# A change to a kernel

A Trainium2 kernel in Tile. Each change is traced through the code before it is run; then its result is given, and at the end why.

## The inputs

From the reference program:

~~~python
D_MODEL = 1024
BATCH = 1
SEQ = 256
DEPTH = 2
N_A_LAYERS = DEPTH // 2
N_B_LAYERS = DEPTH - N_A_LAYERS
DN_HEADS = 8
DN_HEAD_K = 128
DN_HEAD_V = 128
DN_CONV = 4
DN_CHUNK = 64
DN_KEY_WIDTH = DN_HEADS * DN_HEAD_K
DN_VAL_WIDTH = DN_HEADS * DN_HEAD_V
DN_QKV_WIDTH = 2 * DN_KEY_WIDTH + DN_VAL_WIDTH
DN_IN_WIDTH = DN_QKV_WIDTH + DN_VAL_WIDTH + 2 * DN_HEADS
NSA_HEADS = 16
NSA_KV_GROUPS = 4
NSA_HEAD_DIM = 64
NSA_REP = NSA_HEADS // NSA_KV_GROUPS
NSA_WIDTH = NSA_HEADS * NSA_HEAD_DIM
N_BRANCH = 3
CMP_BLOCK = 32
CMP_STRIDE = 16
CMP_HIDDEN = 128
SEL_BLOCK = 64
SEL_TOPK = 16
WINDOW = 512
Q_BLOCK = 128
FORCED_SCORE = 1.0e4
NSA_IN_WIDTH = NSA_WIDTH + N_BRANCH * NSA_WIDTH + N_BRANCH * NSA_HEADS
SHARED_KV_WIDTH = N_BRANCH * 2 * NSA_KV_GROUPS * NSA_HEAD_DIM
ROPE_THETA = 10000.0
NORM_EPS = 1e-6
DEEPNORM_ALPHA = (2.0 * DEPTH) ** 0.25
DEEPNORM_BETA = (8.0 * DEPTH) ** -0.25
kernel_name = 'yoco_gdn_nsa_deepnorm_hybrid'
~~~

The reference program's inputs, by name, type and shape:

~~~text
x: float32 [1, 256, 1024]
a_w_in: float32 [1, 1024, 4112]
a_conv_w: float32 [1, 4, 3072]
a_a_log: float32 [1, 8]
a_dt_bias: float32 [1, 8]
a_norm_w: float32 [1, 128]
a_w_out: float32 [1, 1024, 1024]
a_ln_w: float32 [1, 1024]
a_ln_b: float32 [1, 1024]
s_w_kv: float32 [1024, 1536]
s_pe_k: float32 [32, 64]
s_pe_v: float32 [32, 64]
s_w1_k: float32 [32, 64, 128]
s_w2_k: float32 [128, 64]
s_w1_v: float32 [32, 64, 128]
s_w2_v: float32 [128, 64]
b_w_in: float32 [1, 1024, 4144]
b_w_out: float32 [1, 1024, 1024]
b_ln_w: float32 [1, 1024]
b_ln_b: float32 [1, 1024]
~~~

## The kernel

This version passes the check below. Parts that the changes do not touch are left out, as marked.

~~~python
import math
from contextlib import ExitStack
import numpy as np
import concourse.bass as bass
import concourse.tile as tile
from concourse import mybir
from concourse._compat import with_exitstack
F32 = mybir.dt.float32
F32R = mybir.dt.float32r
BF16 = mybir.dt.bfloat16
AF = mybir.ActivationFunctionType
ALU = mybir.AluOpType
AX = mybir.AxisListType
PSUM = bass.MemoryType.PSUM
P = 128
T = 256
D = 1024
NH = 8
SQRT2 = float((2.0 * 2) ** 0.25)
EPS = 1e-6
UNIT = 129 * 128
NRAW, NSPL, AHEAD, NPOOL, NWARM, FILL0 = 3, 8, 4, 320, 10, 8
NEG = -1e30
C_ID, C_TRI, C_SUF, C_M16, C_BLK, NCON_A = 0, 128, 256, 384, 512, 520
C_CM0, C_CM1, C_ROW, C_BD, C_ROPE, C_KC, NCON_B = 0, 272, 544, 548, 552, 1064, 1192
def make_consts():
    c = np.zeros((P, NCON_A), np.float32)
    p = np.arange(P)[:, None]
    f = np.arange(P)[None, :]
    c[:, C_ID:C_ID + P] = p == f
    c[:, C_TRI:C_TRI + P] = p <= f
# ... lines 32 to 46 left out
    def tab(pos):
        ang = pos.astype(np.float32)[:, None] * inv[None, :]
        co, si = np.cos(ang).astype(np.float32), np.sin(ang).astype(np.float32)
        return np.concatenate([co, co], 1), np.concatenate([-si, si], 1)
# ... lines 51 to 57 left out
    for i, a in enumerate((co, si)):
        a = np.concatenate([a.T, a.T], 0)
        c[:, C_KC + i * 64:C_KC + (i + 1) * 64] = np.tile(a, (1, 4))
    return ca, c
@with_exitstack
def trunk(ctx: ExitStack, tc: tile.TileContext, I: dict, out: bass.AP, dbg=None):
    nc = tc.nc
    V, S, G, PE = nc.vector, nc.scalar, nc.gpsimd, nc.tensor
    cp = ctx.enter_context(tc.tile_pool(name="cp", bufs=1))
    ring = ctx.enter_context(tc.tile_pool(name="ring", bufs=4))
    xp_ = ctx.enter_context(tc.tile_pool(name="xp", bufs=1))
    sm = ctx.enter_context(tc.tile_pool(name="sm", bufs=2))
    dr = ctx.enter_context(tc.tile_pool(name="dr", bufs=1, space=bass.MemoryType.DRAM))
    ph = ExitStack()
    pj = ph.enter_context(tc.tile_pool(name="pj", bufs=3, space=PSUM))
    pg = ph.enter_context(tc.tile_pool(name="pg", bufs=5, space=PSUM))
    b8 = ph.enter_context(tc.tile_pool(name="b8", bufs=7))
    b4 = ph.enter_context(tc.tile_pool(name="b4", bufs=3))
    wk = ph.enter_context(tc.tile_pool(name="wk", bufs=3))
    def big(name, shape, dt=F32):
        return b8.tile(shape, dt, tag="b8", name=name)
    def xtile(tag, name, dt=F32R, shape=(P, 8, T)):
        return xp_.tile(list(shape), dt, tag=tag, name=name)
    def bank(name):
        return pg.tile([P, 512], F32, tag="pg", name=name)
    def pjb(name):
        return pj.tile([P, 512], F32, tag="pj", name=name)
    def dump(name, ap):
        if dbg is not None and name in dbg:
            nc.sync.dma_start(dbg[name], ap)
    order = ([("wqkv", i) for i in range(24)] + [("wz", i) for i in range(8)] +
             [("wo", i) for i in range(8)] + [("skv", i) for i in range(4, 12)] +
             [("skv", i) for i in range(0, 4)] + [("bq", i) for i in range(4)] +
             [("w1", i) for i in range(4)] + [("bq", i) for i in range(4, 8)] +
             [("bz", i) for i in range(24)] + [("bo", i) for i in range(8)])
    index = {k: i for i, k in enumerate(order)}
    raws, splits = {}, {}
    state = {"l": 0, "s": 0}
    def load_to(n):
        while state["l"] < min(n, len(order)):
            k = order[state["l"]]
            t = ring.tile([P, 1024], F32, tag="raw", name=f"raw_{k[0]}_{k[1]}", bufs=NRAW)
            nc.sync.dma_start(t, I[k[0]][k[1]])
            raws[k] = t
            state["l"] += 1
    def split_to(n):
        while state["s"] < min(n, len(order)):
            load_to(state["s"] + NRAW)
            k = order[state["s"]]
            state["s"] += 1
            if k[0] == "w1":
                continue
            r = raws[k]
            h = ring.tile([P, 1024], F32R, tag="whi", name=f"hi_{k[0]}_{k[1]}", bufs=NSPL)
            l = ring.tile([P, 1024], F32R, tag="wlo", name=f"lo_{k[0]}_{k[1]}", bufs=NSPL)
            S.copy(h, r)
            for e, c in ((G, slice(0, NPOOL)), (V, slice(NPOOL, 1024))):
                e.tensor_tensor(l[:, c], r[:, c], h[:, c].bitcast(F32), op=ALU.subtract)
            splits[k] = (h, l)
    def get(k):
        split_to(index[k] + AHEAD)
        return raws[k] if k[0] == "w1" else splits[k]
    def fm_part(ps, k, half, ah, al_):
        wh, wl = get(k)
        wh = wh.rearrange("p (k f) -> p k f", k=8)
        wl = wl.rearrange("p (k f) -> p k f", k=8)
        for kt in range(4 * half, 4 * half + 4):
            PE.matmul(ps[:, 0:T], wh[:, kt, :], ah[:, kt, :], start=kt == 0, stop=False)
            PE.matmul(ps[:, 0:T], wh[:, kt, :], al_[:, kt, :], start=False, stop=False)
            PE.matmul(ps[:, 0:T], wl[:, kt, :], ah[:, kt, :], start=False, stop=kt == 7)
    def proj_fm(k, ah, al_, name):
        ps = pjb(name)
        for half in range(2):
            fm_part(ps, k, half, ah, al_)
        return ps
    def tm_part(ps, k, part, t, ah, al_):
        wh, wl = get(k)
        wh = wh.rearrange("p (k f) -> p k f", k=2)
        wl = wl.rearrange("p (k f) -> p k f", k=2)
        tt = slice(t * P, (t + 1) * P)
        for k4 in range(2):
            kt = part * 2 + k4
            PE.matmul(ps, ah[:, kt, tt], wh[:, k4, :], start=kt == 0, stop=False)
            PE.matmul(ps, al_[:, kt, tt], wh[:, k4, :], start=False, stop=False)
            PE.matmul(ps, ah[:, kt, tt], wl[:, k4, :], start=False, stop=kt == 7)
    fills = []
    def fill(n):
        for _ in range(n):
            if fills:
                fills.pop(0)()
    def add_tm(w, c, ts_, ah, al_, done):
        pst = {}
        def unit(part, t):
            if part == 0:
                pst[t] = pjb(f"p{w}{c}{t}")
            tm_part(pst[t], (w, 4 * c + part), part, t, ah, al_)
            if part == 3:
                done(c, t, pst[t])
        for part in range(4):
            for t in ts_:
                fills.append(lambda part=part, t=t: unit(part, t))
    xT = xtile("x1", "xT", F32)
    wba = cp.tile([P, 8, 16], F32, name="wba")
    nc.scalar.dma_start(wba, I["wba"])
# ... lines 162 to 164 left out
    al = cp.tile([P, 2, NH], F32, name="al")
    nc.scalar.dma_start(al, I["al"].partition_broadcast(P))
    con = cp.tile([P, NCON_A], F32, name="con")
    nc.gpsimd.dma_start(con, I["ca"])
    cw = cp.tile([P, 24, 4], F32, name="cw")
    nc.gpsimd.dma_start(cw, I["cw"])
    load_to(2)
    nw = cp.tile([P, 1], F32, name="nw")
    nc.gpsimd.dma_start(nw, I["nw"])
    ident = con[:, C_ID:C_ID + P]
    tri = con[:, C_TRI:C_TRI + P]
    ones = cp.tile([P, 1], F32, name="ones")
    V.memset(ones, 1.0)
    mhalf = cp.tile([P, 16], F32, name="mhalf")
    G.memset(mhalf, -0.5)
    phalf = cp.tile([P, 16], F32, name="phalf")
    G.memset(phalf, 0.5)
    xh = xtile("xh", "xh")
    xl = xtile("xl", "xl")
    for q in range(4):
        c = slice(2 * q, 2 * q + 2)
        S.copy(xh[:, c, :], xT[:, c, :])
        V.tensor_tensor(xl[:, c, :], xT[:, c, :], xh[:, c, :].bitcast(F32), op=ALU.subtract)
    gps = bank("gps")
    warm = wk.tile([P, 512], BF16, tag="dg", name="warm", bufs=2)
    V.memset(warm, 0.0)
    wps = pjb("warm")
    for _ in range(NWARM):
        PE.matmul(wps, warm[:, 0:P], warm, start=True, stop=True)
    for kt in range(8):
        PE.matmul(gps[0:16, T:2 * T], wba[:, kt, :], xT[:, kt, :], start=kt == 0, stop=kt == 7)
    split_to(2)
    ba = wk.tile([16, T], F32, tag="sq", name="ba", bufs=2)
    V.tensor_copy(ba, gps[0:16, T:2 * T])
    for t in range(2):
        PE.transpose(gps[:, t * 16:(t + 1) * 16], ba[:, t * P:(t + 1) * P], ident[0:16, 0:16])
    lg = gps[:, 0:32].rearrange("p (t a h) -> p t a h", t=2, a=2)
    ea = cp.tile([P, NH], F32, name="ea")
    S.activation(ea, al[:, 0, :], AF.Exp)
    beta = cp.tile([P, 2, NH], F32, name="beta")
# ... lines 205 to 207 left out
    s_ = cp.tile([P, 2, NH], F32, name="s_")
    V.tensor_tensor(s_, lg[:, :, 1, :], al[:, 1:2, :].to_broadcast([P, 2, NH]), op=ALU.add)
    na = cp.tile([P, 2, NH], F32, name="na")
    V.tensor_scalar(na, s_, -1.0, None, op0=ALU.mult)
    V.tensor_tensor(na, na, s_, op=ALU.min)
    e_ = cp.tile([P, 2, NH], F32, name="e_")
    S.activation(e_, na, AF.Exp)
    y_ = cp.tile([P, 2, NH], F32, name="y_")
    V.tensor_scalar_add(y_, e_, 2.0)
    V.reciprocal(y_, y_)
    V.tensor_tensor(y_, y_, e_, op=ALU.mult)
    y2 = cp.tile([P, 2, NH], F32, name="y2")
    V.tensor_tensor(y2, y_, y_, op=ALU.mult)
    po = cp.tile([P, 2, NH], F32, name="po")
    V.tensor_scalar(po, y2, 1.0 / 17.0, None, op0=ALU.mult)
    for k in (15, 13, 11, 9, 7, 5, 3):
        V.scalar_tensor_tensor(po, po, 1.0 / k, y2, op0=ALU.add, op1=ALU.mult)
    V.scalar_tensor_tensor(po, po, 1.0, y_, op0=ALU.add, op1=ALU.mult)
    V.tensor_scalar(s_, s_, 0.0, None, op0=ALU.max)
    V.scalar_tensor_tensor(po, po, 2.0, s_, op0=ALU.mult, op1=ALU.add)
    g = cp.tile([P, 2, NH], F32, name="g")
    for t in range(2):
# ... lines 230 to 233 left out
    gc = cp.tile([P, 24], F32, name="gc")
    def decay():
# ... lines 236 to 238 left out
        for q in range(2):
            hs = slice(4 * q, 4 * q + 4)
            rows = [bank(f"gr{q}{t}") for t in range(2)]
            for t in range(2):
                for h in range(4):
                    u = t * NH + 4 * q + h
                    PE.transpose(rows[t][:, h * P:(h + 1) * P], gc[:, u:u + 1].to_broadcast([P, P]), ident)
            r3 = [r.rearrange("p (h i) -> p h i", h=4) for r in rows]
            def col(o):
                return gc[:, o + 4 * q:o + 4 * q + 4, None].to_broadcast([P, 4, P])
            V.tensor_tensor(E1[:, hs, 0:P], r3[0], col(0), op=ALU.subtract)
            V.tensor_tensor(E1[:, hs, P:T], r3[1], col(16), op=ALU.add)
            V.tensor_tensor(E2[:, hs, :], r3[1], col(8), op=ALU.subtract)
            for e in (E1[:, hs, 0:P], E2[:, hs, :]):
                G.affine_select(e, e, pattern=[[0, 4], [1, P]], base=0, channel_multiplier=-1,
                                compare_op=ALU.is_ge, fill=NEG)
        for q in range(2):
            hs = slice(4 * q, 4 * q + 4)
# ... lines 257 to 259 left out
    E2 = b4.tile([P, NH, P], F32, tag="b4", name="E2")
    def conv_silu(ps, hd, dst=None):
        y = wk.tile([P, T], F32, tag="cv", name=f"cv{hd}", bufs=6)
        xs = wk.tile([P, T], F32, tag="xs", name=f"xs{hd}", bufs=3)
        S.copy(xs, ps[:, 0:T])
        S.activation(y, ps[:, 0:T], AF.Copy, scale=cw[:, hd, 3:4])
        for i in (2, 1, 0):
            s = 3 - i
            V.scalar_tensor_tensor(y[:, s:], xs[:, 0:T - s], cw[:, hd, i:i + 1], y[:, s:],
                                   op0=ALU.mult, op1=ALU.add)
        S.activation(y if dst is None else dst, y, AF.Silu)
        return y
    kf = big("kf", [P, NH, T])
    MT1 = big("MT1", [P, NH, T])
    MT2 = b4.tile([P, NH, P], F32, tag="b4", name="MT2")
    AT1, AT2 = E1, E2
    ssk = cp.tile([P, NH, 2], F32, name="ssk")
    sb = cp.tile([P, NH, 2], F32, name="sb")
    nk = cp.tile([P, NH, 2], F32, name="nk")
    scrM = dr.tile([2 * NH * UNIT], F32, name="scrM")
    scrX = dr.tile([2, P, 256], F32, name="scrX")
    def diag_ap(t):
        return bass.AP(tensor=t.tensor, offset=t.offset, ap=[[16 * 128 + 16, 128], [128, 16], [1, 16]])
    def post_k(h):
# ... lines 284 to 286 left out
        for t in range(2):
            dg = wk.tile([P, P], F32, tag="dg", name=f"dg{h}{t}", bufs=2)
            V.tensor_tensor_reduce(out=dg, in0=kk[:, t * T:t * T + P], in1=ident, scale=1.0, scalar=0.0,
                                   op0=ALU.mult, op1=ALU.add, accum_out=ssk[:, h, t:t + 1])
        V.tensor_scalar_add(ssk[:, h, :], ssk[:, h, :], EPS)
        G.tensor_tensor(nk[:, h, :], ssk[:, h, :], phalf[:, 0:2], op=ALU.pow)
# ... lines 293 to 297 left out
        if h % 4 == 3:
            for t in range(2):
                src = MT1[:, h - 3:h + 1, 0:P] if t == 0 else MT2[:, h - 3:h + 1, :]
                d = bass.AP(tensor=scrM.tensor, offset=scrM.offset + (t * NH + h - 3) * UNIT,
                            ap=[[128, 128], [UNIT, 4], [1, 128]])
# ... lines 303 to 305 left out
    def post_v(h):
        vt = bank(f"vt{h}")
        for t in range(2):
            PE.transpose(vt[:, t * P:(t + 1) * P], vfs[h][:, t * P:(t + 1) * P], ident)
        for t in range(2):
            S.activation(Vt[:, t, h, :], vt[:, t * P:(t + 1) * P], AF.Copy, scale=nk[:, h, t:t + 1])
    for h in range(NH):
        ps = proj_fm(("wqkv", 2 * h), xh, xl, f"pv{h}")
# ... lines 314 to 318 left out
        ps = proj_fm(("wqkv", 2 * h + 1), xh, xl, f"pk{h}")
# ... lines 320 to 322 left out
    ya = wk.tile([P, 2, 16, 16], F32, tag="Y", name="ya", bufs=4)
    yb = wk.tile([P, 2, 16, 16], F32, tag="Y", name="yb", bufs=4)
# ... lines 325 to 328 left out
    Xc = wk.tile([P, 2, 16, 16], F32, tag="Y", name="Xc", bufs=4)
    X = [None, None]
# ... lines 331 to 349 left out
    def inv_expand(t):
        X[t] = big(f"X{t}", [P, 2, NH, P])
        for m in range(2):
            xo = X[t][:, m].rearrange("p u (b i) -> p u b i", b=8)
            V.tensor_tensor(xo, Xc[:, m, t * 8:(t + 1) * 8, None, :].to_broadcast([P, 8, 8, 16]),
                            blk[:, None, :, None].to_broadcast([P, 8, 8, 16]), op=ALU.mult)
        Ms[t] = b4.tile([P, NH, P], F32, tag="b4", name=f"Ms{t}")
        G.tensor_tensor(Ms[t], MT1[:, :, 0:P] if t == 0 else MT2, m16, op=ALU.mult)
    def inv_y16(t, q):
        yp = bank(f"yp{t}{q}")
        for h in range(4):
            PE.matmul(yp[:, h * P:(h + 1) * P], Ms[t][:, 4 * q + h, :], X[t][:, 0, 4 * q + h, :],
                      start=True, stop=True)
        Ys[t, q] = wk.tile([P, 4, P], F32, tag="Y", name=f"Y{t}{q}", bufs=4)
        S.copy(Ys[t, q].rearrange("p a b -> p (a b)"), yp)
    def inv_x16(t, q):
        Y = Ys[t, q]
        x1p = bank(f"x1p{t}{q}")
        x2p = bank(f"x2p{t}{q}")
        for h in range(4):
            PE.matmul(x1p[:, h * P:(h + 1) * P], X[t][:, 1, 4 * q + h, :], Y[:, h, :], start=True, stop=True)
            PE.matmul(x2p[:, h * P:(h + 1) * P], Y[:, h, :], X[t][:, 1, 4 * q + h, :], start=True, stop=True)
        for m, pp in ((0, x1p), (1, x2p)):
            xx = X[t][:, m, 4 * q:4 * q + 4, :].rearrange("p a b -> p (a b)")
            V.tensor_tensor(xx, xx, pp, op=ALU.subtract)
    def inv_y32(t):
        yp = bank(f"y32{t}")
        for h in range(NH):
            for b in range(2):
                l_, h_ = slice(64 * b, 64 * b + 32), slice(64 * b + 32, 64 * b + 64)
                M_ = MT1[l_, h, h_] if t == 0 else MT2[l_, h, h_]
                PE.matmul(yp[h_, h * 32:(h + 1) * 32], M_, X[t][l_, 0, h, l_], start=True, stop=True)
        Ys[t, 2] = wk.tile([P, NH, 32], F32, tag="Y", name=f"Y32{t}", bufs=4)
        for b in range(2):
            h_ = slice(64 * b + 32, 64 * b + 64)
            S.copy(Ys[t, 2][h_].rearrange("p a b -> p (a b)"), yp[h_, 0:256])
    def inv_x32(t):
        Y = Ys[t, 2]
# ... lines 388 to 398 left out
    def inv_y64(t):
        yp = bank(f"y64{t}")
        for h in range(NH):
            M_ = MT1[lo, h, hi] if t == 0 else MT2[lo, h, hi]
            PE.matmul(yp[hi, h * 64:(h + 1) * 64], M_, X[t][lo, 0, h, lo], start=True, stop=True)
        Ys[t, 3] = wk.tile([P, NH, 64], F32, tag="Y", name=f"Y64{t}", bufs=4)
        S.copy(Ys[t, 3][hi].rearrange("p a b -> p (a b)"), yp[hi, :])
    def inv_x64(t):
        xp = bank(f"x64{t}")
        for h in range(NH):
            PE.matmul(xp[lo, h * 64:(h + 1) * 64], Ys[t, 3][hi, h, :], X[t][hi, 1, h, hi], start=True, stop=True)
        V.tensor_scalar(X[t][lo, 1, :, hi], xp[lo, :].rearrange("p (a b) -> p a b", a=8), -1.0, None, op0=ALU.mult)
    sqp = cps
    qfs = {}
    def post_q(h):
        qf = qfs[h]
        sq = wk.tile([P, T], F32, tag="sq", name=f"sq{h}", bufs=2)
        S.activation(sq, qf, AF.Square)
        qk = bank(f"qk{h}")
        PE.matmul(qk[:, 0:T], kf[:, h, 0:P], qf, start=True, stop=True)
        PE.matmul(qk[:, T:T + P], kf[:, h, P:T], qf[:, P:T], start=True, stop=True)
        for t in range(2):
            PE.matmul(sqp[:, 32 + t * 8 + h:33 + t * 8 + h], sq[:, t * P:(t + 1) * P], ones, start=True, stop=True)
        V.scalar_tensor_tensor(AT1[:, h, :], qk[:, 0:T], sb[:, h, 0:1], E1[:, h, :], op0=ALU.mult, op1=ALU.mult)
        V.scalar_tensor_tensor(AT2[:, h, :], qk[:, T:T + P], sb[:, h, 1:2], E2[:, h, :],
                               op0=ALU.mult, op1=ALU.mult)
# ... lines 425 to 430 left out
        ps = proj_fm(("wqkv", 16 + h), xh, xl, f"pq{h}")
# ... lines 432 to 443 left out
    def z_done(c, t, ps):
        S.activation(zs[:, t, c * 512:(c + 1) * 512], ps, AF.Silu)
    for c in range(2):
        add_tm("wz", c, (0, 1), xh, xl, z_done)
    lnp = {}
    def load_ln(nm, t):
        lnp[nm] = t
        nc.gpsimd.dma_start(t, I[nm].partition_broadcast(P))
    Z1 = Vt
    ops = {}
    def s_z1(q):
        zp = bank(f"z1p{q}")
        for h in range(4):
            PE.matmul(zp[:, h * P:(h + 1) * P], X[0][:, 1, 4 * q + h, :], Vt[:, 0, 4 * q + h, :],
                      start=True, stop=True)
        S.copy(Z1[:, 0, 4 * q:4 * q + 4, :].rearrange("p a b -> p (a b)"), zp)
    def s_lp(q):
        lp = bank(f"lp{q}")
        for h in range(4):
            PE.matmul(lp[:, h * P:(h + 1) * P], MT1[:, 4 * q + h, P:T], Z1[:, 0, 4 * q + h, :], start=True, stop=True)
        v2 = Vt[:, 1, 4 * q:4 * q + 4, :].rearrange("p a b -> p (a b)")
        V.tensor_tensor(v2, v2, lp, op=ALU.subtract)
    def s_z2(q):
        zp = bank(f"z2p{q}")
        for h in range(4):
            PE.matmul(zp[:, h * P:(h + 1) * P], X[1][:, 1, 4 * q + h, :], Vt[:, 1, 4 * q + h, :],
                      start=True, stop=True)
        S.copy(Z1[:, 1, 4 * q:4 * q + 4, :].rearrange("p a b -> p (a b)"), zp)
    def s_o1(q):
        op = ops[0, q] = bank(f"o1{q}")
        for h in range(4):
            PE.matmul(op[:, h * P:(h + 1) * P], AT1[:, 4 * q + h, 0:P], Z1[:, 0, 4 * q + h, :], start=True, stop=True)
    def s_o2(q):
        op = ops[1, q] = bank(f"o2{q}")
        for h in range(4):
            c = slice(h * P, (h + 1) * P)
            PE.matmul(op[:, c], AT1[:, 4 * q + h, P:T], Z1[:, 0, 4 * q + h, :], start=True, stop=False)
            PE.matmul(op[:, c], AT2[:, 4 * q + h, :], Z1[:, 1, 4 * q + h, :], start=False, stop=True)
    rr, ogs = {}, {}
    epsq = cp.tile([P, 2, NH], F32, name="epsq")
    def rms(t, q):
        sq = wk.tile([P, 4, P], F32, tag="Y", name=f"osq{t}{q}", bufs=4)
        S.activation(sq.rearrange("p a b -> p (a b)"), ops[t, q], AF.Square)
        ms = sm.tile([P, 4], F32, tag="ms", name=f"ms{t}{q}")
        V.tensor_reduce(ms, sq, axis=AX.X, op=ALU.add)
        V.scalar_tensor_tensor(ms, ms, 1.0 / 128, epsq[:, t, 4 * q:4 * q + 4], op0=ALU.mult, op1=ALU.add)
        rr[t, q] = sm.tile([P, 4], F32, tag="r", name=f"r{t}{q}", bufs=4)
        G.tensor_tensor(rr[t, q], ms, mhalf[:, 0:4], op=ALU.pow)
    def gate(t, q):
        og = ogs[t, q] = wk.tile([P, 4, P], F32, tag="Y", name=f"og{t}{q}", bufs=4)
        for h in range(4):
            c = (4 * q + h) * P
            V.scalar_tensor_tensor(og[:, h, :], ops[t, q][:, h * P:(h + 1) * P], rr[t, q][:, h:h + 1],
                                   zs[:, t, c:c + P], op0=ALU.mult, op1=ALU.mult)
    def out_t(t, q):
        tp = bank(f"otp{t}{q}")
        for h in range(4):
            PE.transpose(tp[:, h * P:(h + 1) * P], ogs[t, q][:, h, :], ident)
        oh = oTh[:, 4 * q:4 * q + 4, t * P:(t + 1) * P]
        tp3 = tp.rearrange("p (a b) -> p a b", a=4)
        S.activation(oh, tp3, AF.Copy, scale=nw)
        V.scalar_tensor_tensor(oTl[:, 4 * q:4 * q + 4, t * P:(t + 1) * P], tp3, nw, oh.bitcast(F32),
                               op0=ALU.mult, op1=ALU.subtract)
    fill(1)
    post_q(NH - 1)
    V.tensor_scalar(epsq, sqp[:, 32:48].rearrange("p (t h) -> p t h", t=2), EPS, EPS * 128,
                    op0=ALU.add, op1=ALU.mult)
    inv_x64(0)
    inv_y64(1)
    fill(1)
    s_z1(0)
    s_z1(1)
    inv_x64(1)
    fill(1)
    s_lp(0)
    s_lp(1)
    s_o1(0)
    fill(2)
    s_z2(0)
    s_z2(1)
    rms(0, 0)
    fill(2)
    s_o2(0)
    rms(1, 0)
    fill(2)
    gate(0, 0)
    gate(1, 0)
    s_o1(1)
    rms(0, 1)
    fill(2)
    oTh = big("oTh", [P, 8, T], F32R)
    oTl = big("oTl", [P, 8, T], F32R)
    out_t(0, 0)
    s_o2(1)
    rms(1, 1)
    fill(2)
    out_t(1, 0)
    fill(4)
    xt_ = big("xtok", [P, 2, D])
    nc.scalar.dma_start(xt_, I["xtok"])
    lna = big("lna", [P, 2, D])
    load_ln("alw", lna[:, 0, :])
    load_ln("alb", lna[:, 1, :])
    gate(0, 1)
    gate(1, 1)
    dump("Z", Z1)
    def residual_ln(pst, xin, t, w, b, dst):
        st = sm.tile([P, 2, 6], F32, tag="st", name=f"st_{w}{t}")
        for c in range(2):
            cc = slice(c * 512, (c + 1) * 512)
            V.scalar_tensor_tensor(dst[:, cc], xin[:, cc], SQRT2, pst[c], op0=ALU.mult, op1=ALU.add)
            V.bn_stats(st[:, c, :], dst[:, cc])
        mv = sm.tile([P, 2], F32, tag="mv", name=f"mv_{w}{t}")
        V.bn_aggr(mv, st.rearrange("p a b -> p (a b)"))
        V.tensor_scalar_add(mv[:, 1:2], mv[:, 1:2], EPS)
        G.tensor_tensor(mv[:, 1:2], mv[:, 1:2], mhalf[:, 0:1], op=ALU.pow)
        for c in range(2):
            cc = slice(c * 512, (c + 1) * 512)
            V.scalar_tensor_tensor(dst[:, cc], dst[:, cc], mv[:, 0:1], lnp[w][:, cc], op0=ALU.subtract, op1=ALU.mult)
            V.scalar_tensor_tensor(dst[:, cc], dst[:, cc], mv[:, 1:2], lnp[b][:, cc], op0=ALU.mult, op1=ALU.add)
    def transpose_split(src, t, q, dh, dl, nb):
        tp = nb(f"tp_{dh.name}{t}{q}")
        for h in range(4):
            PE.transpose(tp[:, h * P:(h + 1) * P], src(4 * q + h), ident)
        tp3 = tp[:, 0:512].rearrange("p (a b) -> p a b", a=4)
        oh = dh[:, 4 * q:4 * q + 4, t * P:(t + 1) * P]
        S.copy(oh, tp3)
        V.tensor_tensor(dl[:, 4 * q:4 * q + 4, t * P:(t + 1) * P], tp3, oh.bitcast(F32), op=ALU.subtract)
    x1 = xtile("x1", "x1", F32, (P, 2, D))
    x1h = xtile("xh", "x1h")
    x1l = xtile("xl", "x1l")
    po_ = {}
    def o_done(c, t, ps):
        po_[t, c] = ps
        if c == 1:
            residual_ln([po_[t, 0], po_[t, 1]], xt_[:, t, :], t, "alw", "alb", x1[:, t, :])
    for t in range(2):
        for c in range(2):
            add_tm("wo", c, (t,), oTh, oTl, o_done)
    fill(2)
    out_t(0, 1)
    out_t(1, 1)
    fill(2)
    fill(12)
    for q in range(2):
        transpose_split(lambda k: x1[:, 0, k * P:(k + 1) * P], 0, q, x1h, x1l, bank)
    dump("x1", x1)
    ph.close()
    ph = ctx.enter_context(ExitStack())
    pj = ph.enter_context(tc.tile_pool(name="pjb", bufs=2, space=PSUM))
    ps_ = ph.enter_context(tc.tile_pool(name="ps", bufs=2, space=PSUM))
    pt_ = ph.enter_context(tc.tile_pool(name="pt", bufs=1, space=PSUM))
    b8 = ph.enter_context(tc.tile_pool(name="b8b", bufs=2))
    wk = ph.enter_context(tc.tile_pool(name="wkb", bufs=2))
    cb = wk.tile([P, NCON_B], F32, name="cb", bufs=1)
    nc.gpsimd.dma_start(cb, I["cb"])
    w2 = wk.tile([P, 320], F32, name="w2", bufs=1)
    nc.gpsimd.dma_start(w2, I["w2"])
    wg = wk.tile([P, 8, P], F32, tag="zz0", name="wg", bufs=1)
    G.memset(wg[:, :, 48:P], 0.0)
    nc.gpsimd.dma_start(wg[:, :, 0:48], I["bg"])
    def sbank(name):
        return ps_.tile([P, 2, 512], F32, tag="s", name=name)
    def tbank(name):
        return pt_.tile([P, 512], F32, tag="t", name=name)
    def obank(name):
        return pt_.tile([P, 512], F32, tag="o", name=name)
    def rope(src, n, t, which, name):
# ... lines 612 to 614 left out
        A = wk.tile([P, n, 64], F32, tag="ra", name=f"ra{name}", bufs=6)
        B = wk.tile([P, n, 64], F32, tag="ra", name=f"rb{name}", bufs=6)
        V.tensor_tensor(A, s3, co[:, None, :].to_broadcast([P, n, 64]), op=ALU.mult)
        V.tensor_tensor(B[:, :, 0:32], s3[:, :, 32:64], si[:, None, 0:32].to_broadcast([P, n, 32]), op=ALU.mult)
        V.tensor_tensor(B[:, :, 32:64], s3[:, :, 0:32], si[:, None, 32:64].to_broadcast([P, n, 32]), op=ALU.mult)
        G.tensor_tensor(A, A, B, op=ALU.add)
        res = []
        for q in range(n // 4):
            HL = wk.tile([P, 4, 2, 64], F32R, tag="hl", name=f"hl{name}{q}", bufs=3)
            a4 = A[:, 4 * q:4 * q + 4, :]
            S.copy(HL[:, :, 0, :], a4)
            V.tensor_tensor(HL[:, :, 1, :], a4, HL[:, :, 0, :].bitcast(F32), op=ALU.subtract)
            res.append(HL.rearrange("p a b d -> p a (b d)").bitcast(F32))
        return res
    kh = wk.tile([P, 4, 528], F32R, name="kh", bufs=1)
    kl = wk.tile([P, 4, 528], F32R, name="kl", bufs=1)
    vt_ = wk.tile([P, 2, 2, 4, 65], F32, name="vtok", bufs=1)
# ... lines 632 to 635 left out
    def kv_done(c, t, ps):
        kind = c - 1
        S.copy(vt_[:, kind, t, :, 0:64], ps[:, 256:512].rearrange("p (a d) -> p a d", d=64))
        HL, = rope(ps[:, 0:256], 4, t, 2, f"k{kind}{t}")
        kq.append((kind, t, HL))
    def k_post():
        kind, t, HL = kq.pop(0)
        tp = tbank(f"ktp{kind}{t}")
        for g_ in range(4):
            PE.transpose(tp[:, g_ * P:(g_ + 1) * P], HL[:, g_, :], ident)
        tp3 = tp.rearrange("p (a b) -> p a b", a=4)
        c0 = t * 272 + kind * P
        c = slice(c0, c0 + P)
        S.copy(kh[0:64, :, c], tp3[0:64])
        V.tensor_copy(kh[64:128, :, c], tp3[0:64])
        S.copy(kl[0:64, :, c], tp3[64:128])
        V.tensor_copy(kl[64:128, :, c], tp3[64:128])
    for t in range(2):
        for c in (1, 2):
            add_tm("skv", c, (t,), x1h, x1l, kv_done)
    fill(6)
    for q in range(2):
        transpose_split(lambda k: x1[:, 1, k * P:(k + 1) * P], 1, q, x1h, x1l, tbank if q else obank)
    k_post()
    fill(4)
    k_post()
    fill(4)
    k_post()
    fill(2)
    C2 = wk.tile([P, 2, 8, 5, 16], F32, tag="zz3", name="C2", bufs=1)
    G.memset(C2[:, :, :, 4, :], 0.0)
    for a, nm in enumerate(("pek", "pev")):
        pe_ = sm.tile([P, 16], F32, tag="pe", name=nm)
        nc.gpsimd.dma_start(pe_, I[nm])
        for m in range(2):
            G.tensor_copy(C2[:, a, :, 4, m], pe_[:, m * 8:(m + 1) * 8])
    for a in range(2):
        for gp in range(2):
            ps = proj_fm(("skv", 2 * a + gp), x1h, x1l, f"pc{a}{gp}")
            pv = ps[:, 0:T].rearrange("p (n m c) -> p m n c", n=16, m=8, c=2)
            for g2 in range(2):
                src = pv[64 * g2:64 * g2 + 64]
                S.copy(C2[0:64, a, :, 2 * gp + g2, :], src[:, :, :, 0])
                V.tensor_copy(C2[64:128, a, :, 2 * gp + g2, :], src[:, :, :, 1])
            if kq:
                k_post()
    hid = wk.tile([P, 2, 4, 16], F32, name="hid", bufs=1)
    G.memset(hid, 0.0)
    vbd = wk.tile([32, 4, 2, 65], F32, name="vbd", bufs=1)
    bd = cb[0:32, C_BD:C_BD + 2]
    def compress(a):
        w1 = [get(("w1", 2 * a + n0)).rearrange("p (m h) -> p m h", m=8) for n0 in range(2)]
        hp = tbank(f"hp{a}") if a else obank(f"hp{a}")
        for m in range(16):
            n0 = m // 8
            PE.matmul(hp[:, 0:75], w1[n0][:, m % 8, :], C2[:, a, m % 8, :, n0:n0 + 15], start=m == 0, stop=m == 15)
        hb = sm.tile([P, 1], F32, tag="hb", name=f"hb{a}")
        V.tensor_copy(hb, hp[:, 60:61])
        S.activation(hid[:, a, :, 0:15], hp[:, 0:60].rearrange("p (g n) -> p g n", g=4), AF.Silu, bias=hb)
    def compressed_k():
        kcp = obank("kcp")
        hk = hid[:, 0].rearrange("p g n -> p (g n)")
        PE.matmul(kcp[:, 0:64], w2[:, 0:128], hk, start=True, stop=True)
        PE.matmul(kcp[:, 64:128], w2[:, 128:256], hk, start=True, stop=True)
        kc = sm.tile([P, 64], F32, tag="kc", name="kc")
        kc2 = sm.tile([P, 64], F32, tag="kc2", name="kc2")
        V.tensor_tensor(kc, kcp[:, 0:64], cb[:, C_KC:C_KC + 64], op=ALU.mult)
        V.tensor_tensor(kc2, kcp[:, 64:128], cb[:, C_KC + 64:C_KC + 128], op=ALU.mult)
        V.tensor_tensor(kc, kc, kc2, op=ALU.add)
        kc3 = kc.rearrange("p (g n) -> p g n", g=4)
        S.copy(kh[:, :, 256:272], kc3)
        V.tensor_tensor(kl[:, :, 256:272], kc3, kh[:, :, 256:272].bitcast(F32), op=ALU.subtract)
    def compressed_v():
        vcp = tbank("vcp")
        for g_ in range(4):
            hr = sm.tile([P, 2, 16], F32, tag="hr", name=f"hr{g_}")
            G.tensor_copy(hr, hid[:, 1, g_:g_ + 1, :].to_broadcast([P, 2, 16]))
            PE.matmul(vcp[0:32, g_ * 64:(g_ + 1) * 64], hr.rearrange("p a b -> p (a b)"), w2[:, 256:320],
                      start=True, stop=True)
        for g_ in range(4):
            V.tensor_tensor(vbd[:, g_, :, 0:64], vcp[0:32, None, g_ * 64:(g_ + 1) * 64].to_broadcast([32, 2, 64]),
                            bd[:, :, None].to_broadcast([32, 2, 64]), op=ALU.mult)
        G.tensor_copy(vbd[:, :, :, 64], bd[:, None, :].to_broadcast([32, 4, 2]))
    qT = [b8.tile([P, 8, T], F32R, tag="b8", name=f"qT{i}") for i in range(2)]
    qq = []
    def q_done(c, t, ps):
        for q, HL in enumerate(rope(ps, 8, t, 0, f"q{c}{t}")):
            qq.append((c, t, q, HL))
    def q_post():
        c, t, q, HL = qq.pop(0)
        tp = tbank(f"qtp{c}{t}{q}")
        for h in range(4):
            PE.transpose(tp[:, h * P:(h + 1) * P], HL[:, h, :], ident)
        S.copy(qT[c][:, 4 * q:4 * q + 4, t * P:(t + 1) * P], tp.rearrange("p (a b) -> p a b", a=4))
    zz = {}
    def bz_done(c, t, ps):
        i = 2 * t + c // 3
        if i not in zz:
            zz[i] = wk.tile([P, 1536], F32, tag=f"zz{i}", name=f"zz{i}", bufs=1)
        th = wk.tile([P, 512], F32, tag="ra", name=f"th{c}{t}", bufs=6)
        S.activation(th, ps, AF.Tanh, scale=0.5)
        V.scalar_tensor_tensor(zz[i][:, (c % 3) * 512:(c % 3 + 1) * 512], th, 1.0, ps, op0=ALU.add, op1=ALU.mult)
    def zview(t, c0, n):
        i, o = c0 // 1536, c0 % 1536
        return zz[2 * t + i][:, o:o + n]
    add_tm("bq", 0, (0, 1), x1h, x1l, q_done)
    fill(4)
    compress(0)
    fill(2)
    compress(1)
    compressed_k()
    fill(2)
    compressed_v()
    add_tm("bq", 1, (0, 1), x1h, x1l, q_done)
    for i in range(4):
        fill(2)
        q_post()
    for c in range(6):
        add_tm("bz", c, (0, 1), x1h, x1l, bz_done)
    for i in range(4):
        fill(1)
        q_post()
    wgh = wk.tile([P, 8, P], F32R, tag="zz2", name="wgh", bufs=1)
    wgl = wk.tile([P, 8, P], F32R, tag="zz1", name="wgl", bufs=1)
    S.copy(wgh, wg)
    V.tensor_tensor(wgl, wg, wgh.bitcast(F32), op=ALU.subtract)
    gt = cp.tile([P, 2, 48], F32, name="gt")
    gp = obank("gp")
    for kt in range(8):
        PE.matmul(gp[:, 0:T], wgh[:, kt, :], x1h[:, kt, :], start=kt == 0, stop=False)
        PE.matmul(gp[:, 0:T], wgh[:, kt, :], x1l[:, kt, :], start=False, stop=False)
        PE.matmul(gp[:, 0:T], wgl[:, kt, :], x1h[:, kt, :], start=False, stop=kt == 7)
    gf = sm.tile([48, T], F32, tag="gf", name="gf", bufs=1)
    V.tensor_copy(gf, gp[0:48, 0:T])
    fill(1)
    gq = tbank("gq")
    for t in range(2):
        PE.transpose(gq[:, t * 48:(t + 1) * 48], gf[:, t * P:(t + 1) * P], ident[0:48, 0:48])
    g2 = gt.rearrange("p t c -> p (t c)")
    S.activation(g2, gq[:, 0:96], AF.Exp, scale=-1.0)
    V.tensor_scalar(g2, g2, 1.0, 2.0, op0=ALU.add, op1=ALU.mult)
    V.reciprocal(g2, g2)
    g0 = gt[:, 0, :].rearrange("p (h b) -> p h b", b=3)[:, :, 0]
    V.tensor_scalar(g0, g0, cb[:, C_ROW:C_ROW + 1], None, op0=ALU.mult)
    units = []
    for g_ in range(4):
        units += [(0, 4 * g_ + 2 * i) for i in range(2)]
        units += [(1, 4 * g_ + i) for i in range(4)]
    U = {}
    def scores(u):
        t, h = u
        sp = sbank(f"s{t}{h}")
        for j in range(2):
            hh = h + j if t == 0 else h
            lq = qT[hh // 8][:, hh % 8, t * P:(t + 1) * P]
            n = 272 if t == 0 or j == 0 else 256
            c0 = 272 if t == 1 and j == 1 else 0
            for i, kk in enumerate((kh, kl)):
                PE.matmul(sp[:, j, 0:n], lq, kk[:, hh // 4, c0:c0 + n], start=i == 0, stop=i == 1)
        U[u] = [sp]
    def softmax(u):
        t, h = u
        sp = U[u][0]
        cm = cb[:, C_CM0:C_CM0 + 272] if t == 0 else cb[:, C_CM1:C_CM1 + 272]
        if t == 0:
            V.tensor_tensor(sp[:, :, 0:272], sp[:, :, 0:272], cm[:, None, :].to_broadcast([P, 2, 272]), op=ALU.add)
        else:
            V.tensor_tensor(sp[:, 1, 0:256], sp[:, 1, 0:256], cm[:, 0:256], op=ALU.add)
            V.tensor_tensor(sp[:, 0, 256:272], sp[:, 0, 256:272], cm[:, 256:272], op=ALU.add)
        mx = sm.tile([P, 6], F32, tag="mx", name=f"mx{t}{h}", bufs=4)
        pt = wk.tile([P, 2, 2, P], F32, tag="hl", name=f"pt{t}{h}", bufs=3)
        Pc = U[u + ("c",)]
        s4 = sp[:, :, 0:256].rearrange("p j (b k) -> p j b k", b=2)
        if t == 0:
            V.tensor_reduce(mx[:, 0:4].rearrange("p (j b) -> p j b", j=2), s4, axis=AX.X, op=ALU.max, negate=True)
            V.tensor_reduce(mx[:, 4:6], sp[:, :, 256:272], axis=AX.X, op=ALU.max, negate=True)
            for j in range(2):
                for b in range(2):
                    S.activation(pt[:, j, b, :], s4[:, j, b, :], AF.Exp, bias=mx[:, 2 * j + b:2 * j + b + 1])
                S.activation(Pc[:, j, :], sp[:, j, 256:272], AF.Exp, bias=mx[:, 4 + j:5 + j])
        else:
            V.tensor_reduce(mx[:, 0:2], s4.rearrange("p j b k -> p b j k"), axis=AX.XY, op=ALU.max, negate=True)
            V.tensor_reduce(mx[:, 4:5], sp[:, 0, 256:272], axis=AX.X, op=ALU.max, negate=True)
            for b in range(2):
                S.activation(pt[:, :, b, :], s4[:, :, b, :], AF.Exp, bias=mx[:, b:b + 1])
            S.activation(Pc[:, h % 2, :], sp[:, 0, 256:272], AF.Exp, bias=mx[:, 4:5])
        U[u].append(pt)
    def transposes(u):
        t, h = u
        pt = U[u][1]
        tp = tbank(f"ptp{t}{h}")
        for j in range(2):
            for b in range(2):
                PE.transpose(tp[:, (2 * j + b) * P:(2 * j + b + 1) * P], pt[:, j, b, :], ident)
        PT = wk.tile([P, 2, 2, P], F32, tag="ra", name=f"PT{t}{h}", bufs=6)
        (S.copy if U["n"] % 2 else V.tensor_copy)(PT.rearrange("p a b c -> p (a b c)"), tp)
        U["n"] += 1
        U[u].append(PT)
    def readout(t, h):
        g_ = h // 4
        last = U[(t, h) if t == 0 else (t, h + 1)][0]
        PE.transpose(last[0:32, 1, 272:400], U[t, h, "c"].rearrange("p a b -> p (a b)"), ident)
        PcT = wk.tile([32, P], F32, tag="PcT", name=f"PcT{t}{h}", bufs=2)
        S.copy(PcT, last[0:32, 1, 272:400])
        op = obank(f"op{t}{h}")
        o3 = op[:, 0:390].rearrange("p (r b d) -> p r b d", r=2, b=3)
        for r in range(2):
            PT = U[0, h][2] if t == 0 else U[1, h + r][2]
            for b in range(2):
                if t == 0:
                    PE.matmul(o3[:, r, 1 + b, :], PT[:, r, b, :], vt_[:, b, 0, g_, :], start=True, stop=True)
                else:
                    for j in range(2):
                        PE.matmul(o3[:, r, 1 + b, :], PT[:, j, b, :], vt_[:, b, j, g_, :], start=j == 0, stop=j == 1)
        PE.matmul(o3[:, :, 0, :], PcT, vbd[:, g_, :, :], start=True, stop=True)
        rc = sm.tile([P, 2, 3], F32, tag="rc", name=f"rc{t}{h}")
        V.reciprocal(rc, o3[:, :, :, 64])
        V.tensor_tensor(rc, rc, gt[:, t, h * 3:h * 3 + 6].rearrange("p (r b) -> p r b", b=3), op=ALU.mult)
        W = wk.tile([P, 2, 3, 64], F32, tag="W", name=f"W{t}{h}", bufs=2)
        for r in range(2):
            G.tensor_tensor(W[:, r], zview(t, (h + r) * 192, 192).rearrange("p (b d) -> p b d", b=3),
                            rc[:, r, :, None].to_broadcast([P, 3, 64]), op=ALU.mult)
        V.tensor_tensor(W, W, o3[:, :, :, 0:64], op=ALU.mult)
        o_ = zview(t, h * 192, 128).rearrange("p (r d) -> p r d", r=2)
        G.tensor_tensor(o_, W[:, :, 0, :], W[:, :, 1, :], op=ALU.add)
        G.tensor_tensor(o_, o_, W[:, :, 2, :], op=ALU.add)
    U["n"] = 0
    for t in range(2):
        for h in range(0, 16, 2):
            U[t, h, "c"] = None
    def start(u):
        t, h = u
        if t == 0 or h % 2 == 0:
            U[t, h, "c"] = wk.tile([P, 2, 16], F32, tag="Pc", name=f"Pc{t}{h}", bufs=4)
        elif t == 1:
            U[t, h, "c"] = U[t, h - 1, "c"]
        scores(u)
    bTh = xtile("xh", "bTh")
    bTl = xtile("xl", "bTl")
    pb_ = {}
    lnw, lnb = (b8.tile([P, D], F32, tag="b8", name=nm) for nm in ("blw", "blb"))
    def bo_done(c, t, ps):
        pb_[t, c] = ps
        if c == 1:
            residual_ln([pb_[t, 0], pb_[t, 1]], x1[:, t, :], t, "blw", "blb", x1[:, t, :])
            nc.sync.dma_start(out[t * P:(t + 1) * P, :], x1[:, t, :])
    def merge(t):
        for q in range(2):
            transpose_split(lambda k: zview(t, k * 384, 128), t, q, bTh, bTl, tbank if q else obank)
        for c in range(2):
            add_tm("bo", c, (t,), bTh, bTl, bo_done)
    fill(FILL0)
    n = len(units)
    for i in range(n + 2):
        if i < n:
            start(units[i])
            fill(1)
        if 1 <= i <= n:
            transposes(units[i - 1])
        if i < n:
            softmax(units[i])
        if i >= 2:
            t, h = units[i - 2]
            if t == 0:
                readout(t, h)
            elif h % 2:
                readout(t, h - 1)
        if i == n - 2:
            fill(len(fills))
            merge(0)
        fill(1)
    load_ln("blw", lnw)
    load_ln("blb", lnb)
    fill(len(fills))
    merge(1)
    fill(len(fills))
def _fm(w, cols, n):
    a = w[:, cols].reshape(8, P, n, P)
    return np.ascontiguousarray(a.transpose(2, 1, 0, 3)).reshape(n, P, 1024)
def _tm(w, cols, n):
    a = w[:, cols].reshape(4, 2, P, n, 512)
    return np.ascontiguousarray(a.transpose(3, 0, 2, 1, 4)).reshape(4 * n, P, 1024)
def layout(inp):
    A = {k: np.asarray(v) for k, v in inp.items()}
    x = A["x"][0]
# ... lines 921 to 935 left out
    o["alw"], o["alb"] = A["a_ln_w"][0], A["a_ln_b"][0]
    o["blw"], o["blb"] = A["b_ln_w"][0], A["b_ln_b"][0]
    kv = A["s_w_kv"]
    o["skv"] = np.concatenate([_fm(kv, r(512), 4), _tm(kv, r(512, 1536), 2)])
# ... lines 940 to 951 left out
    o["bg"] = b[:, gcols].reshape(8, P, 48).transpose(1, 0, 2)
    o["bo"] = _tm(A["b_w_out"][0], r(1024), 2)
    o["ca"], o["cb"] = make_consts()
    return {k: np.ascontiguousarray(v) for k, v in o.items()}
def kernel(**inputs):
# ... lines 957 to 961 left out
    for name, a in layout(inputs).items():
        arrays[f"in_{name}"] = a
        aps[name] = nc.dram_tensor(f"in_{name}", a.shape, mybir.dt.from_np(a.dtype), kind="ExternalInput").ap()
    out = nc.dram_tensor("out_0", (T, D), F32, kind="ExternalOutput").ap()
# ... lines 966 to 970 left out
~~~

## The check

Each version is built for the chip and then run in the instruction-level simulator with its race detector on. The run must end, and the outputs must be finite and agree with the reference within bounds. A version can fail by a data race, a semaphore race, a deadlock, NaN or inf, wrong values, a read of memory that it has not written, or a refusal by the build. The simulator fills memory that was never written with NaN and refuses most reads of bytes that still belong to an earlier tile. Tile gives a tile its slot at its first write; tiles of one tag take their slots in the order in which the code first writes them, while other ready work may be reordered; a deadlock over slots is found when the kernel is built.

## Change 1, to the kernel above

~~~diff
--- before.py
+++ after.py
@@ -19,7 +19,10 @@
 SQRT2 = float((2.0 * 2) ** 0.25)
 EPS = 1e-6
 UNIT = 129 * 128
-NRAW, NSPL, AHEAD, NPOOL, NWARM, FILL0 = 3, 8, 4, 320, 10, 8
+NRAW, NSPL, AHEAD, NPOOL, NWARM = 3, 8, 4, 320, 10
+UNITS = "001101101101101101011111"
+FA = [5, 2] + [1] * 24
+FB = [3, 2] + [1] * 24
 NEG = -1e30
 C_ID, C_TRI, C_SUF, C_M16, C_BLK, NCON_A = 0, 128, 256, 384, 512, 520
 C_CM0, C_CM1, C_ROW, C_BD, C_ROPE, C_KC, NCON_B = 0, 272, 544, 548, 552, 1064, 1192
@@ -732,6 +735,7 @@
         i = 2 * t + c // 3
         if i not in zz:
             zz[i] = wk.tile([P, 1536], F32, tag=f"zz{i}", name=f"zz{i}", bufs=1)
+        zdone.add((c, t))
         th = wk.tile([P, 512], F32, tag="ra", name=f"th{c}{t}", bufs=6)
         S.activation(th, ps, AF.Tanh, scale=0.5)
         V.scalar_tensor_tensor(zz[i][:, (c % 3) * 512:(c % 3 + 1) * 512], th, 1.0, ps, op0=ALU.add, op1=ALU.mult)
@@ -752,6 +756,10 @@
         q_post()
     for c in range(6):
         add_tm("bz", c, (0, 1), x1h, x1l, bz_done)
+    zdone = set()
+    def need_z(t, cols):
+        while not all((c, t) in zdone for c in range(-(-cols // 512))):
+            fill(1)
     for i in range(4):
         fill(1)
         q_post()
@@ -777,14 +785,14 @@
     V.reciprocal(g2, g2)
     g0 = gt[:, 0, :].rearrange("p (h b) -> p h b", b=3)[:, :, 0]
     V.tensor_scalar(g0, g0, cb[:, C_ROW:C_ROW + 1], None, op0=ALU.mult)
-    units = []
-    for g_ in range(4):
-        units += [(0, 4 * g_ + 2 * i) for i in range(2)]
-        units += [(1, 4 * g_ + i) for i in range(4)]
-    U = {}
+    order0 = [(0, h) for h in range(0, 16, 2)]
+    order1 = [(1, h) for h in range(16)]
+    units = [order0.pop(0) if k == "0" else order1.pop(0) for k in UNITS]
+    S_, PT_, PTT, PC, PCT = {}, {}, {}, {}, {}
+    cnt = {"n": 0}
     def scores(u):
         t, h = u
-        sp = sbank(f"s{t}{h}")
+        sp = S_[u] = sbank(f"s{t}{h}")
         for j in range(2):
             hh = h + j if t == 0 else h
             lq = qT[hh // 8][:, hh % 8, t * P:(t + 1) * P]
@@ -792,10 +800,9 @@
             c0 = 272 if t == 1 and j == 1 else 0
             for i, kk in enumerate((kh, kl)):
                 PE.matmul(sp[:, j, 0:n], lq, kk[:, hh // 4, c0:c0 + n], start=i == 0, stop=i == 1)
-        U[u] = [sp]
     def softmax(u):
         t, h = u
-        sp = U[u][0]
+        sp = S_[u]
         cm = cb[:, C_CM0:C_CM0 + 272] if t == 0 else cb[:, C_CM1:C_CM1 + 272]
         if t == 0:
             V.tensor_tensor(sp[:, :, 0:272], sp[:, :, 0:272], cm[:, None, :].to_broadcast([P, 2, 272]), op=ALU.add)
@@ -803,8 +810,10 @@
             V.tensor_tensor(sp[:, 1, 0:256], sp[:, 1, 0:256], cm[:, 0:256], op=ALU.add)
             V.tensor_tensor(sp[:, 0, 256:272], sp[:, 0, 256:272], cm[:, 256:272], op=ALU.add)
         mx = sm.tile([P, 6], F32, tag="mx", name=f"mx{t}{h}", bufs=4)
-        pt = wk.tile([P, 2, 2, P], F32, tag="hl", name=f"pt{t}{h}", bufs=3)
-        Pc = U[u + ("c",)]
+        pt = PT_[u] = wk.tile([P, 2, 2, P], F32, tag="hl", name=f"pt{t}{h}", bufs=3)
+        if t == 0 or h % 2 == 0:
+            PC[t, h] = wk.tile([P, 2, 16], F32, tag="Pc", name=f"Pc{t}{h}", bufs=4)
+        Pc = PC[t, h - h % 2]
         s4 = sp[:, :, 0:256].rearrange("p j (b k) -> p j b k", b=2)
         if t == 0:
             V.tensor_reduce(mx[:, 0:4].rearrange("p (j b) -> p j b", j=2), s4, axis=AX.X, op=ALU.max, negate=True)
@@ -819,35 +828,36 @@
             for b in range(2):
                 S.activation(pt[:, :, b, :], s4[:, :, b, :], AF.Exp, bias=mx[:, b:b + 1])
             S.activation(Pc[:, h % 2, :], sp[:, 0, 256:272], AF.Exp, bias=mx[:, 4:5])
-        U[u].append(pt)
     def transposes(u):
         t, h = u
-        pt = U[u][1]
+        pt = PT_[u]
         tp = tbank(f"ptp{t}{h}")
         for j in range(2):
             for b in range(2):
                 PE.transpose(tp[:, (2 * j + b) * P:(2 * j + b + 1) * P], pt[:, j, b, :], ident)
-        PT = wk.tile([P, 2, 2, P], F32, tag="ra", name=f"PT{t}{h}", bufs=6)
-        (S.copy if U["n"] % 2 else V.tensor_copy)(PT.rearrange("p a b c -> p (a b c)"), tp)
-        U["n"] += 1
-        U[u].append(PT)
+        PT = PTT[u] = wk.tile([P, 2, 2, P], F32, tag="ra", name=f"PT{t}{h}", bufs=6)
+        (S.copy if cnt["n"] % 2 else V.tensor_copy)(PT.rearrange("p a b c -> p (a b c)"), tp)
+        cnt["n"] += 1
+        if t == 0 or h % 2:
+            h -= h % 2
+            c = S_[u][0:32, 1, 272:400]
+            PE.transpose(c, PC[t, h].rearrange("p a b -> p (a b)"), ident)
+            PCT[t, h] = wk.tile([32, P], F32, tag="PcT", name=f"PcT{t}{h}", bufs=2)
+            S.copy(PCT[t, h], c)
     def readout(t, h):
         g_ = h // 4
-        last = U[(t, h) if t == 0 else (t, h + 1)][0]
-        PE.transpose(last[0:32, 1, 272:400], U[t, h, "c"].rearrange("p a b -> p (a b)"), ident)
-        PcT = wk.tile([32, P], F32, tag="PcT", name=f"PcT{t}{h}", bufs=2)
-        S.copy(PcT, last[0:32, 1, 272:400])
+        need_z(t, (h + 2) * 192)
         op = obank(f"op{t}{h}")
         o3 = op[:, 0:390].rearrange("p (r b d) -> p r b d", r=2, b=3)
         for r in range(2):
-            PT = U[0, h][2] if t == 0 else U[1, h + r][2]
+            PT = PTT[0, h] if t == 0 else PTT[1, h + r]
             for b in range(2):
                 if t == 0:
                     PE.matmul(o3[:, r, 1 + b, :], PT[:, r, b, :], vt_[:, b, 0, g_, :], start=True, stop=True)
                 else:
                     for j in range(2):
                         PE.matmul(o3[:, r, 1 + b, :], PT[:, j, b, :], vt_[:, b, j, g_, :], start=j == 0, stop=j == 1)
-        PE.matmul(o3[:, :, 0, :], PcT, vbd[:, g_, :, :], start=True, stop=True)
+        PE.matmul(o3[:, :, 0, :], PCT[t, h], vbd[:, g_, :, :], start=True, stop=True)
         rc = sm.tile([P, 2, 3], F32, tag="rc", name=f"rc{t}{h}")
         V.reciprocal(rc, o3[:, :, :, 64])
         V.tensor_tensor(rc, rc, gt[:, t, h * 3:h * 3 + 6].rearrange("p (r b) -> p r b", b=3), op=ALU.mult)
@@ -859,56 +869,66 @@
         o_ = zview(t, h * 192, 128).rearrange("p (r d) -> p r d", r=2)
         G.tensor_tensor(o_, W[:, :, 0, :], W[:, :, 1, :], op=ALU.add)
         G.tensor_tensor(o_, o_, W[:, :, 2, :], op=ALU.add)
-    U["n"] = 0
-    for t in range(2):
-        for h in range(0, 16, 2):
-            U[t, h, "c"] = None
-    def start(u):
-        t, h = u
-        if t == 0 or h % 2 == 0:
-            U[t, h, "c"] = wk.tile([P, 2, 16], F32, tag="Pc", name=f"Pc{t}{h}", bufs=4)
-        elif t == 1:
-            U[t, h, "c"] = U[t, h - 1, "c"]
-        scores(u)
-    bTh = xtile("xh", "bTh")
-    bTl = xtile("xl", "bTl")
+    bT = []
     pb_ = {}
-    lnw, lnb = (b8.tile([P, D], F32, tag="b8", name=nm) for nm in ("blw", "blb"))
-    def bo_done(c, t, ps):
-        pb_[t, c] = ps
-        if c == 1:
+    def merge(t, k0, n, nb):
+        tp = nb(f"tp_b{t}{k0}")
+        for k in range(n):
+            PE.transpose(tp[:, k * P:(k + 1) * P], zview(t, (k0 + k) * 384, 128), ident)
+        tp3 = tp[:, 0:n * P].rearrange("p (a b) -> p a b", a=n)
+        oh = bT[0][:, k0:k0 + n, t * P:(t + 1) * P]
+        S.copy(oh, tp3)
+        V.tensor_tensor(bT[1][:, k0:k0 + n, t * P:(t + 1) * P], tp3, oh.bitcast(F32), op=ALU.subtract)
+    def bo_unit(t, c, part):
+        if part == 0:
+            pb_[t, c] = pjb(f"pbo{c}{t}")
+        tm_part(pb_[t, c], ("bo", 4 * c + part), part, t, *bT)
+        if part == 3 and c == 1:
             residual_ln([pb_[t, 0], pb_[t, 1]], x1[:, t, :], t, "blw", "blb", x1[:, t, :])
             nc.sync.dma_start(out[t * P:(t + 1) * P, :], x1[:, t, :])
-    def merge(t):
-        for q in range(2):
-            transpose_split(lambda k: zview(t, k * 384, 128), t, q, bTh, bTl, tbank if q else obank)
-        for c in range(2):
-            add_tm("bo", c, (t,), bTh, bTl, bo_done)
-    fill(FILL0)
+    def add_bo(t, pairs):
+        for c, part in pairs:
+            fills.append(lambda c=c, part=part: bo_unit(t, c, part))
+    ready = []
+    def advance():
+        if cnt["t0"] == 8:
+            cnt["t0"] = 0
+            cnt["bo"] = 1
+            while fills:
+                fill(1)
+            bT.extend((xtile("xh", "bTh"), xtile("xl", "bTl")))
+            split_to(len(order))
+            for nm in ("blw", "blb"):
+                load_ln(nm, ring.tile([P, D], F32, tag="raw", name=nm, bufs=NRAW))
+            fills.append(lambda: merge(0, 0, 4, tbank))
+            fills.append(lambda: merge(0, 4, 4, obank))
+            add_bo(0, [(c, part) for c in range(2) for part in range(4)])
+        while cnt["bo"] and ready:
+            g_ = ready.pop(0)
+            fills.append(lambda g_=g_: merge(1, 2 * g_, 2, obank))
+            add_bo(1, [(0, g_), (1, g_)])
+    cnt.update(t0=0, bo=0)
     n = len(units)
     for i in range(n + 2):
+        fill(FA[i])
         if i < n:
-            start(units[i])
-            fill(1)
+            scores(units[i])
+        fill(FB[i])
         if 1 <= i <= n:
             transposes(units[i - 1])
         if i < n:
             softmax(units[i])
         if i >= 2:
             t, h = units[i - 2]
-            if t == 0:
-                readout(t, h)
-            elif h % 2:
-                readout(t, h - 1)
-        if i == n - 2:
-            fill(len(fills))
-            merge(0)
+            if t == 0 or h % 2:
+                readout(t, h - h % 2)
+                if t == 0:
+                    cnt["t0"] += 1
+                elif h % 4 == 3:
+                    ready.append(h // 4)
+                advance()
+    while fills:
         fill(1)
-    load_ln("blw", lnw)
-    load_ln("blb", lnb)
-    fill(len(fills))
-    merge(1)
-    fill(len(fills))
 def _fm(w, cols, n):
     a = w[:, cols].reshape(8, P, n, P)
     return np.ascontiguousarray(a.transpose(2, 1, 0, 3)).reshape(n, P, 1024)
~~~

### Trace

1. Hunks in order.
 - Constants: `FILL0` goes; `UNITS`, `FA`, `FB` arrive.
 - `bz_done` records `(c, t)` in `zdone`; `need_z` issues fills until the columns exist.
 - Units come from `UNITS`; the `U` store becomes `S_`, `PT_`, `PTT`, `PC`, `PCT`.
 - `softmax` allocates `Pc` (tag "Pc", 4 slots).
 - `transposes` takes over the Pc transpose into `S_[u][0:32, 1, 272:400]` and the copy to `PcT` (2 slots).
 - `readout` calls `need_z` and reads `PTT`, `PCT`.
 - The tail: `merge` by column block, `bo_unit`, `add_bo`, `advance`. `bTh`/`bTl` stay in tags "xh"/"xl"; `blw`/`blb` move from "b8" to "raw".

2. Do the lists have the right lengths? `UNITS` has 24 characters, with zeros at 0, 1, 4, 7, 10, 13, 16, 18: 8 zeros and 16 ones, matching `order0` and `order1`. `FA` and `FB` have 26 entries and the loop runs `n + 2` = 26 trips. Indices hold.
 Units: 0 (0,0), 1 (0,2), 2 (1,0), 3 (1,1), 4 (0,4), 5 (1,2), 6 (1,3), 7 (0,6), 8 (1,4), 9 (1,5), 10 (0,8), 11 (1,6), 12 (1,7), 13 (0,10), 14 (1,8), 15 (1,9), 16 (0,12), 17 (1,10), 18 (0,14), 19 to 23 (1,11) to (1,15).

3. Is `zdone` bound before use? `add_tm("bz", ...)` only appends closures. `zdone = set()` precedes the first `fill(1)` after it, and the earlier bq fills are exactly used up (8 of 8, twice). It is bound.

4. Can `need_z` spin with `fills` empty, or a readout precede its gate columns? The bz queue holds 48 units; chunk c finishes t=0 at unit 8c+7 and t=1 at 8c+8. Five are consumed before the loop. Trip 0 issues 5+3 (total 13), trip 1 four (17), then two each.
 Trip 2: `readout(0, 0)` needs 384 columns, chunk 0; 19 issued. Trip 6: `readout(0, 4)` needs 1152, chunks 0 to 2, unit 23; 27 issued. Trip 15: `readout(0, 10)` needs 2304, chunks 0 to 4, unit 39; 45 issued. Trip 17 exhausts all 48, before trip 18 needs all six. No spin, and every column has its writer first.

5. Do `zz` slots collide with `wg`, `wgh`, `wgl`? `zz0` is first written at bz unit 7 and `zz2` at unit 8, after only five units have been issued around the gate matmuls. `wgl` in `zz1` is read by those matmuls too, and chunk 3 is later. The old readers precede the new writers.

6. "s" has 2 slots of two banks. In trip i, `scores(units[i])` takes one slot while `transposes(units[i - 1])` still uses the other. `scores` of trip i+1 needs the slot of unit i-1, whose last accessors are softmax in trip i-1 and `S.copy(PCT[t, h], c)` in trip i. No wait points at later code. Columns 272:400 of the second half lie beyond the scores (at most 272), and Tile orders PE, VectorE and ScalarE on that bank; the Trainium skill's PSUM page says such accesses collide if unordered, and all accesses are through one tile, so the ordering is derived.

7. Is `Pc` fully written before its transpose? For t=0 both `Pc[:, j, :]` are written in softmax. For t=1 the even unit writes half 0 and the odd unit half 1, both into `PC[t, h - h % 2]`; only an odd unit transposes it. The split pair: (1,10) softmax in trip 17, (0,14) in 18, (1,11) in 19, transposed in trip 20. Two Pc tiles are live of four.
 `PcT`: written in trip i+1, read in trip i+2; the next is written at the earliest just before that read and the third at least a trip later. Two slots suffice.

8. "ra" has 6 slots, shared by `PT` and `th`. Longest life: PT(1,10), written in trip 18, read in trip 21; between come PT(0,14), PT(1,11), PT(1,12), and no `th`, since bz ended at trip 17. An ordinary pair adds at most two `th`: PT even, two `th`, PT odd, next PT, five in all. No cycle. "hl": `pt` written in trip i, read in i+1; three slots suffice.

9. When does `advance` fire? Unit 18, (0,14), reads out in trip 20, making `t0` 8. `ready` then holds 0 and 1 (units 6 and 12); the reset to 0 prevents a second firing. `h` in the loop is unmodified, so `h % 4 == 3` gives groups 0, 1, 2, 3 in trips 8, 14, 21, 25. The last is appended in trip 25 and drained by `while fills`.

10. May `bTh`/`bTl` take "xh"/"xl"? All readers of `x1h`, `x1l` are bz, bq, skv and gate matmuls and, for `x1h`, the VectorE subtract in `transpose_split`, issued before; `while fills` precedes the allocation. Contents: t=0 blocks k 0-3 and 4-7 are merged before `add_bo(0, ...)`. For t=1, `merge(1, 2 * g_, 2, obank)` writes kt 2g, 2g+1, exactly what `kt = part * 2 + k4` reads with part = g. `zview(1, k * 384, 128)` for those k holds heads 4g to 4g+3, finished when g enters `ready`. Every block is written before being read.

11. pj banks: 2. `pb_[0,0]` and `pb_[0,1]` fill both; `residual_ln` releases them after t=0's last unit. FIFO order then lets t=1 open its two at g=0 and keep them through g=3. The interleaved groups sit in different banks, so the `first_mm` clearing that the Trainium skill's PSUM page describes per bank does not cross. No other `pjb` follows. `start=kt == 0` and `stop=kt == 7` still mark first and last.

12. Weights: `split_to(len(order))` leaves all eight bo splits in eight slots; t=1's order 0, 4, 1, 5 needs all eight still live, and nothing allocates "whi" afterwards. bz splits in those slots have been read by then.

13. `blw`, `blb` in "raw": [P, 1024] F32, the same shape, 3 slots. All loads have been issued, so they displace raw bo tiles already read by the copy and subtract. `lnp` is set before any `bo_unit` runs. Use as `lnp[w][:, cc]` matches the 2-D tile. SBUF gains no tag.

14. "t" and "o" have one bank each. `merge` finishes with its bank inside one fill; `readout` calls `need_z` before `op = obank(...)`, so no fill runs while `op` is open. New operands: PE transposes F32 to PSUM, ScalarE and VectorE read PSUM, GpSimd only SBUF and DMA issue. All are allowed; n=2 gives a 256-column view on both sides.

15. Weighing: no fault is found. The riskiest new access is the long-lived t=1 accumulation with matching partial `bT` blocks; the in-order append in `ready` with `merge` queued ahead of `add_bo(1, [(0, g_), (1, g_)])` closes it. The forecast is a pass; the remaining doubt is in the scheduler's handling of slots.

Verdict before the run: it passes the check (chance of passing: 88 in 100).

### Result

The version passed the check.

## Why change 1 passed

A near version read memory that it had not written, or went out of bounds:

~~~text
RuntimeError: Attempt to read data for sbuf tensor bTh_4281 (id: 607) accessed memory that's potentially conflicting with
  - x1h_2033 (line 83, id: 255)
~~~

From that version to this one:

~~~diff
--- before.py
+++ after.py
@@ -906,5 +906,5 @@
         while cnt["bo"] and ready:
             g_ = ready.pop(0)
-            fills.append(lambda: merge(1, 2 * g_, 2, obank))
+            fills.append(lambda g_=g_: merge(1, 2 * g_, 2, obank))
             add_bo(1, [(0, g_), (1, g_)])
     cnt.update(t0=0, bo=0)
~~~

The weakest place is the backlog in `advance`. With `UNITS`, groups 0 and 1 enter `ready` in trips 8 and 14, while `cnt["bo"]` is still 0. The eighth t=0 readout comes in trip 20, so that single call pops both.

Each queued merge runs later, when `fill` pops it. In the near version, `lambda: merge(1, 2 * g_, 2, obank)` reads `g_` of that call only then, after the loop has left it at 1. Both merges would write blocks 2 and 3 of t=1, and nothing writes blocks 0 and 1.

`add_bo(1, [(0, g_), (1, g_)])` passes numbers at once, so part 0 still reads blocks 0 and 1. `bTh` sits in tag "xh", formerly `x1h`, and those bytes were still `x1h`'s. That is the message's pair; the exact matmul is likely `tm_part` with part 0 and t=1.

`lambda g_=g_:` fixes the value when queued, so groups 0 and 1 write blocks 0 to 1 and 2 to 3. Groups 2 and 3 arrive in separate calls, trips 21 and 25. The rule is Python's late binding, from the code; the refused read is the checker's.

The trace in hindsight. The forecast was right. Step 10 decided it: blocks 2g and 2g+1 are what part g reads, each written first. Step 9 counted correctly that `ready` holds 0 and 1 when `advance` fires in trip 20.

The trace took the queued merges' `g_` as given and never asked when the lambda reads it. Step 15 named the order "with `merge` queued ahead", which the near version also has, so order alone does not close the risk.

The pass settles step 15's doubt about slots for this build and simulator; a chip was not run.

To carry over. When a change queues closures inside a loop for later execution, check whether each loop variable is bound at queueing or read at the call, and trace a call in which the loop runs more than once.
